# A change to a kernel

A Trainium2 kernel in raw Bass. Each change is traced through the code before it is run; then its result is given, and at the end why.

## The inputs

From the reference program:

~~~python
D_MODEL = 1024
BATCH = 1
SEQ = 256
DEPTH = 2
N_A_LAYERS = DEPTH // 2
N_B_LAYERS = DEPTH - N_A_LAYERS
GLA_HEADS = 4
GLA_KEY_DIM = D_MODEL // 2
GLA_VAL_DIM = D_MODEL
GLA_HK = GLA_KEY_DIM // GLA_HEADS
GLA_HV = GLA_VAL_DIM // GLA_HEADS
GLA_GATE_RANK = 16
GLA_GATE_NORM = 16.0
GLA_CHUNK = 64
A_PROJ = 2 * GLA_KEY_DIM + 2 * GLA_VAL_DIM + GLA_GATE_RANK
SWA_HEAD_DIM = 64
SWA_Q_HEADS = D_MODEL // SWA_HEAD_DIM
SWA_GROUP = 8
SWA_KV_HEADS = SWA_Q_HEADS // SWA_GROUP
WINDOW = 128
BLOCK = 128
KV_PROJ = 2 * SWA_KV_HEADS * SWA_HEAD_DIM
REL_BUCKETS = 32
REL_MAX_DIST = 128
D_FF = 4 * D_MODEL
EPS = 1e-6
NEG = -1e30
DEPTH_2 = 1
GRID_W = 64
HEAD_DIM_A = 128
N_Q_HEADS_A = 8
N_KV_HEADS_A = 2
ROPE_THETA = 10000.0
Q_BLOCK = 128
HEAD_DIM_B = 64
N_HEADS_PER_DIL = 4
DIL_PAIRS = ((128, 1), (512, 4), (2048, 16))
N_HEADS_B = N_HEADS_PER_DIL * len(DIL_PAIRS)
BAND_BLOCK = 64
N_REL_BUCKETS = 32
REL_MAX_DIST_2 = 1024
D_FF_2 = 4 * D_MODEL
D_PLE = 256
NORM_EPS = 1e-6
def setup_inputs(seed=0):
    out = dict(first_inputs(seed))
    for name, value in second_inputs(seed + 1).items():
        if name != "x":
            out[name + "_2"] = value
    return out
def setup_inputs(seed=0):
    import zlib
    import numpy as np
    out = dict(_drawn_inputs(seed))
    spreads = {}
    factors = {'a_onorm': 5.153,
     'kv_norm': 8.0,
     'b_sinks': 6.324,
     'ln_mlp': 3.58,
     'ln_final': 2.669,
     'norm_mix_g_2': 4.493,
     'b_gate_2': 8.0,
     'q_norm_g_2': 8.0,
     'k_norm_g_2': 8.0,
     'norm_ple_g_2': 62.84,
     'norm_mlp_g_2': 3.688}
    for name, (base, spread) in spreads.items():
        noise = np.random.default_rng([zlib.crc32(name.encode()), seed]).standard_normal(out[name].shape)
        drawn = base * np.exp(spread * noise) if base else spread * noise
        out[name] = __import__('jax').numpy.asarray(drawn.astype(out[name].dtype))
    for name, factor in factors.items():
        out[name] = (out[name] * factor).astype(out[name].dtype)
    return out
~~~

## The kernel

This version passes the check below. Parts that the changes do not touch are left out, as marked.

~~~python
from contextlib import ExitStack
import concourse.bass as bass
from concourse import mybir
import numpy as np
ALU = mybir.AluOpType
ACT = mybir.ActivationFunctionType
F32 = mybir.dt.float32
F32R = mybir.dt.float32r
I32 = mybir.dt.int32
AX = mybir.AxisListType.X
T, D, FF = 256, 1024, 4096
EPS = 1e-6
# ... lines 13 to 15 left out
    def then_inc(self, *a):
        return self
# ... lines 18 to 29 left out
        self.n, self.used, self.held, self.met, self.before = {}, {}, {}, {}, {}
# ... lines 31 to 34 left out
    def up(self, name, key=0, step=1):
        self.n[name] = self.n.get(name, 0) + step
        self.value[name, key] = (name, self.n[name])
        return self.sem(name), step
    def up_dma(self, name, key=0):
        return self.up("d_" + name, key, 16)
    def at(self, name, key=0):
        if not self.counted:
            return self.value.get((name, key), (name, 0))
        return self.value[name, key]
    def dma(self, name, key=0):
        return self.at("d_" + name, key)
    def due(self, who, *events):
        for name, v in events:
            if v and self.met.get((who, name), 0) < v:
                self.met[who, name] = v
                yield self.sem(name), v
# ... lines 52 to 72 left out
    def emptied(self, tile):
        return self.sem("ps%d_read" % (self.tile[tile][0] if tile in self.tile else 0)), 1
# ... lines 75 to 77 left out
    def empty(self, tile):
        b, n, _ = self.tile.get(tile, (0, 0, 0))
        return "ps%d_read" % b, n
# ... lines 81 to 94 left out
class Views:
    def __init__(self, S, A):
# ... lines 97 to 112 left out
        self.qt, self.kt, self.kd = M[:, 4096:5120], M[:, 5120:6144], M[:, 6144:7168]
# ... lines 114 to 182 left out
def tensor_program(pe, K, V):
# ... lines 184 to 197 left out
    def due(*events):
        return K.due("pe", *events)
# ... lines 200 to 240 left out
    def block(src, kt, n):
        j = turn["block"]
        turn["block"] += 1
        if not K.counted:
            K.blocks.append((src, kt, n))
        hi = V.hi[:, j % NS, 0:kt * n].rearrange("p (k n) -> p k n", k=kt)
        lo = V.lo[:, j % NS, 0:kt * n].rearrange("p (k n) -> p k n", k=kt)
        return j, hi, lo
    def gemm_a(name, w, c0, n, xT, ready, hook=None, after=None):
        kt = xT[0].shape[1]
        for f in range(0, n, 256):
            m = min(256, n - f)
            j, hi, lo = block(w[:, c0 + f:c0 + f + m], kt, m)
# ... lines 254 to 266 left out
            else:
                for i in range(0, m, 128):
                    mi = min(128, m - i)
                    t = weights_stand(b[0:mi, 2 * i:2 * i + 256], j, hi, lo, slice(i, i + mi), xT, range(kt), ready,
# ... lines 271 to 310 left out
    def gemm_b(name, w, c0, n, xT, ready, pairs=None, short=()):
        xT = xT if isinstance(xT[0], list) else [k_tiles(part) for part in xT]
        kt = len(xT[0])
        for f in range(0, n, 512):
            m = min(512, n - f)
            per = min(kt, SLOT // m)
            bs = acc_pair() if pairs is None else [2 * pairs, 2 * pairs + 1]
            bank = {}
            for k0 in range(0, kt, per):
                j, hi, lo = block(w[k0 * 128:(k0 + per) * 128, c0 + f:c0 + f + m], per, m)
                for c in range(2):
# ... lines 322 to 325 left out
                    t = weights_move(bank[c][:, 0:mc], j, hi, lo, slice(0, mc), xT, slice(c * 128, c * 128 + 128),
                                     range(k0, k0 + per), k0, ready, k0 == 0, k0 + per == kt)
                    if k0 + per == kt:
# ... lines 329 to 331 left out
                if k0 + per == kt:
# ... lines 333 to 337 left out
        K.value[name, key] = K.at("w_used", turn["block"] - 1)
# ... lines 339 to 414 left out
    def mlp(l, up, down, s, after):
# ... lines 416 to 419 left out
        def down_chunk(c4):
            up_parts = [k_tiles(part) for part in uT[c4 % 2]]
            for kk in range(2):
                k0 = c4 * 4 + kk * 2
                j, hi, lo = block(down[k0 * 128:k0 * 128 + 256, :], 2, D)
                for n in range(2):
                    for c in range(2):
                        if k0 == 0:
                            dn[n, c] = take(("dn", l, n, c), 2 * c + n)
                        t = weights_move(dn[n, c], j, hi, lo, slice(n * 512, n * 512 + 512), up_parts,
                                         slice(c * 128, c * 128 + 128), range(kk * 2, kk * 2 + 2), kk * 2,
# ... lines 431 to 433 left out
        def last_chunk(c4):
            blocks, up_parts = [], [k_tiles(part) for part in uT[c4 % 2]]
            for kk in range(2):
                k0 = c4 * 4 + kk * 2
                blocks.append(block(down[k0 * 128:k0 * 128 + 256, :], 2, D))
            for n, c in ((0, 0), (0, 1), (1, 0), (1, 1)):
# ... lines 440 to 442 left out
                for kk, (j, hi, lo) in enumerate(blocks):
                    t = weights_move(dn[n, c], j, hi, lo, nl, up_parts, sl, range(kk * 2, kk * 2 + 2), kk * 2,
                                     lambda k: K.at("u_lo", (l, 2 * c4 + 1)), False, kk == 1)
                    if (n, c) == (1, 1) and kk == 0:
# ... lines 447 to 472 left out
    kt_, qt, VV, AT = V.kt, V.qt, V.V, V.AT
# ... lines 474 to 518 left out
    def attn_gla():
        for h2 in range(2):
            tile = ("at", h2)
            b = take(tile, misc())
            for w in due(K.at("kt"), K.at("qt")):
# ... lines 524 to 534 left out
        for h in range(4):
            t = mm(b[:, h * 128:h * 128 + 128], V.kx[:, h, :, :].rearrange("p c t -> p (c t)"),
                   V.qx[:, h, :, :].rearrange("p c t -> p (c t)"), True, True)
        t.then_inc(*K.filled(("ax",)))
        b = take(("ac",), misc())
        for h2 in range(2):
            for c2 in range(2):
                for j in range(2):
                    a = (2 * h2 + j) * 256 + c2 * 128
                    n = (2 * h2 + c2) * 64
                    t = mm(b[64 * j:64 * j + 64, n:n + 64], V.kd[:, a:a + 64], qt[:, a + 64:a + 128], True, True)
        t.then_inc(*K.filled(("ac",)))
        yield
        for c2, h2 in ((0, 0), (1, 0), (0, 1), (1, 1)):
            tile = ("o", c2, h2)
            b = take(tile, misc())
            for w in due(K.empty(("at", 1)), K.empty(("ax",)), K.empty(("ac",)),
                         *[K.empty(("v", 512 * h2, c)) for c in range(2)]):
                pe.wait_ge(*w)
            for j in range(2):
                h = 2 * h2 + j
                out, cols = b[:, j * 256:j * 256 + 256], slice(h * 256, h * 256 + 256)
                t = mm(out, AT[:, h * 256 + c2 * 128:h * 256 + c2 * 128 + 128], VV[:, c2, cols], True, c2 == 0)
                if c2:
                    t = mm(out, V.AX[:, h * 128:h * 128 + 128], VV[:, 0, cols], False, True)
            t.then_inc(*K.filled(tile))
            if c2:
                yield
    attn = attn_gla()
    def k_and_v():
        yield from g
        yield from gemm_b(("v",), W, 1024, 1024, hT, h_ready(0))
    def gates_and_scores():
        yield from gates()
        yield
        for _ in range(3):
            next(attn)
            yield
    run_all((k_and_v(), 1), (gates_and_scores(), 1))
    gg = gemm_b(("gt",), W, 2048, 1024, hT, h_ready(0))
    for _ in range(6):
        next(gg)
        next(attn, None)
    next(gg)
    turn_parts("to", V.O, 0, K.at("gated", 0))
    run_all((gg, 1))
    last_use("hT_free", 1)
    project("pa", A["a_w_out"][0], 1, "to", lambda: turn_parts("to", V.O, 1, K.at("gated", 1)))
    mlp(0, A["w_up"][0], A["w_down"][0], 1, 2)
    last_use("mlp_end", 0)
    kvT, oT = yT, yT
    jq, hq, lq = block(A["b_w_q"][0][:, 0:256], 8, 256)
    jk, hk, lk = block(A["w_kv"], 8, 256)
    cols = [slice(0, 128), slice(128, 256)]
    q_bank = take(("q2",), 6)
    k_bank = take(("kk",), 7)
    def q_part(i, ks):
        return weights_stand(q_bank[:, 256 * i:256 * i + 256], jq, hq, lq, cols[i], hT, ks, h_ready(2),
                             i == 0 and ks[0] == 0, ks[-1] == 7)
    def kv_part(i, ks):
        return weights_stand((v_bank if i else k_bank)[:, 0:256], jk, hk, lk, cols[i], kvT, ks,
                             lambda k: K.empty(("nt", 2, k // 2)), ks[0] == 0, ks[-1] == 7)
    q_part(0, range(4))
    norm_rest(2)
    q_part(1, range(4))
    kv_part(0, range(4))
    v_bank = take(("vt",), 3)
    kv_part(1, range(4))
    q_part(0, range(4, 8))
    t = q_part(1, range(4, 8))
    t.then_inc(*K.filled(("q2",)))
    K.value["w_used", jq] = K.full(("q2",))
    rows_scale(2)
    kv_part(0, range(4, 8)).then_inc(*K.filled(("kk",)))
    kv_part(1, range(4, 8)).then_inc(*K.filled(("vt",)))
    K.value["w_used", jk] = K.full(("vt",))
    def q_ready(p):
        return K.empty(("q2",) if p < 2 else ("q", p))
    def scores(p):
        tile = ("sc", p)
# ... lines 615 to 621 stand in the diff
            mm(w_[:, j, 0:128], V.QT[r0:r0 + 64, p, 0:128], V.KT[r0:r0 + 64, kv, 0:128], True, True)
            t = mm(w_[:, j, 128:384], V.QT[r0:r0 + 64, p, 128:256], V.KT[r0:r0 + 64, kv, :], True, True)
        t.then_inc(*K.filled(tile))
    def turned(p):
        tile = ("pt", p)
        s = V.sw_s(p)
        take(tile, 6, 7)
        b = K.pair(tile, 384)
        for h in (1, 0):
            for w in due(K.at("sw_p", (p, h))):
                pe.wait_ge(*w)
            for n in range(3):
                t = tr(b[:, h, n * 128:n * 128 + 128], s[:, h, n * 128:n * 128 + 128])
        t.then_inc(*K.filled(tile))
    def values(p):
        tile = ("pv", p)
        v = V.sw_v(p)
        kv = p // 4
        w_ = take(tile, 2 + p % 2)[:, 0:256]
        for w in due(K.empty(("pt", p)), K.empty(("kv",))):
            pe.wait_ge(*w)
        v0, v1 = V.VW[:, 0, 64 * kv:64 * kv + 64], V.VW[:, 1, 64 * kv:64 * kv + 64]
        rows = [slice(0, 64), slice(64, 128)]
        for h in range(2):
            mm(w_[rows[h], 0:128], v0, v[:, h, 0:128], True, True)
        for h in range(2):
            mm(w_[rows[h], 128:256], v0, v[:, h, 128:256], True, False)
        for h in range(2):
            t = mm(w_[rows[h], 128:256], v1, v[:, h, 256:384], False, True)
        t.then_inc(*K.filled(tile))
    def v_turned():
        b = take(("kv",), 2)
        for w in due(K.empty(("vt",))):
            pe.wait_ge(*w)
        for c in range(2):
            t = tr(b[:, c * 128:c * 128 + 128], V.VT[:, c * 128:c * 128 + 128])
        t.then_inc(*K.filled(("kv",)))
    def window():
        scores(0)
        yield
        scores(1)
        v_turned()
        for i in range(1, 10):
            yield
            if i < 7:
                scores(i + 1)
            if i < 9:
                turned(i - 1)
            if i > 1:
                values(i - 2)
    def q_products():
        for f in (256, 512, 768):
            j, hi, lo = block(A["b_w_q"][0][:, f:f + 256], 8, 256)
            for i in range(2):
                tile = ("q", f // 128 + i)
                b = take(tile, 4 + i)
                t = weights_stand(b[:, 0:256], j, hi, lo, cols[i], hT, range(8), h_ready(2), True, True)
                t.then_inc(*K.filled(tile))
                yield
            K.value["w_used", j] = K.full(tile)
    def projection():
        w, o_parts = A["b_w_out"][0], [k_tiles(part) for part in oT]
        for k0, n in ((0, 0), (0, 1), (4, 0), (4, 1)):
            j, hi, lo = block(w[k0 * 128:k0 * 128 + 512, 512 * n:512 * n + 512], 4, 512)
            for c in range(2):
                tile = ("pr", n, c)
                if k0 == 0:
                    take(tile, 4 * (1 - n) + c)
                if (k0, n, c) == (4, 1, 1):
                    norm_early(3)
                t = weights_move(K.bank(tile), j, hi, lo, slice(0, 512), o_parts, slice(c * 128, c * 128 + 128),
                                 range(k0, k0 + 4), k0, lambda k: K.empty(("pv", k)), k0 == 0, k0 == 4)
                if k0:
                    t.then_inc(*K.filled(tile))
                elif c:
                    t.then_inc(*K.up("w_used", j))
                yield
            if k0:
                K.value["w_used", j] = K.full(("pr", n, 1))
    mix = window()
# ... lines 702 to 781 left out
    def fu_turned(h):
# ... lines 783 to 787 left out
        for kt in range(2):
            for c in range(2):
                t = tr(b[:, kt * 256 + c * 128:kt * 256 + c * 128 + 128],
                       s[:, c * 256 + kt * 128:c * 256 + kt * 128 + 128])
        t.then_inc(*K.filled(tile))
    def fu_values(h):
# ... lines 794 to 798 left out
        for kt in range(2):
            t = mm(b[:, 0:256], V.QA[:, kt, 1280 + (h // 4) * 128:1408 + (h // 4) * 128],
                   p[:, kt * 256:kt * 256 + 256], kt == 0, kt == 1)
# ... lines 802 to 913 left out
def vector_program(dve, K, V):
# ... lines 915 to 919 left out
    def due(*events):
        return K.due("dve", *events)
# ... lines 922 to 933 left out
    def lows_to(n):
        while block["lo"] < min(n, len(K.blocks)):
            j = block["lo"]
            block["lo"] += 1
            _, kt, m = K.blocks[j]
            r, h, l = V.raw[:, j % 3, 0:kt * m], V.hi[:, j % NS, 0:kt * m], V.lo[:, j % NS, 0:kt * m]
            half = kt * m // 2
# ... lines 941 to 959 left out
    def gemm_b(n, kt, evac):
        for f in range(0, n, 512):
            m = min(512, n - f)
            per = min(kt, SLOT // m)
            for k0 in range(0, kt, per):
                take()
                for c in range(2):
                    if k0 + per == kt:
# ... lines 968 to 1060 left out
    def mlp(l, s, after):
        state = {"n": 0, "late": []}
        def fill(n):
            tile = ("up", l, n // 2 * 2, n % 2 * 256)
# ... lines 1065 to 1084 left out
        def down_chunk():
            for kk in range(2):
# ... lines 1087 to 1122 left out
    bc, e1, qt, kt_, kd, O, AT = V.bc, V.e1, V.qt, V.kt, V.kd, V.O, V.AT
# ... lines 1124 to 1165 left out
    def gates():
# ... lines 1167 to 1212 left out
        tt(kt_, kt_, V.kT, ALU.mult).then_inc(*K.up("kt"))
# ... lines 1214 to 1229 left out
    def attn_gla():
        for h2 in range(2):
            tile = ("at", h2)
            for w in due(K.full(tile), K.at("at_zero"), K.dma("msk")):
                dve.wait_ge(*w)
            for n in range(4):
                t = dve.copy_predicated(AT[:, h2 * 512 + n * 128:h2 * 512 + n * 128 + 128], S["mask"][:, :],
                                        K.bank(tile)[:, n * 128:n * 128 + 128])
            t.then_inc(*K.emptied(tile))
        yield
        yield
        yield
        for c2, h2 in ((0, 0), (1, 0), (0, 1), (1, 1)):
            for w in due(K.empty(("o", c2, h2))):
                dve.wait_ge(*w)
            for j in range(2):
                h = 2 * h2 + j
                n = h * 2 + c2
                s = O[:, c2, h * 256:h * 256 + 256]
                for w in due(*([ev["sq"]] if "sq" in ev else [])):
                    dve.wait_ge(*w)
                ev["sq"] = step(dve.tensor_tensor_reduce(S["sq"][:, 0:256], s, s, 1.0, 0.0, ALU.mult, ALU.add,
                                                         st[:, 8 + n:9 + n]))
                K.value["o_ssq", 0] = ev["sq"]
            if c2:
                yield
        yield
        for w in due(K.at("o_rstd"), K.dma("bc", 3)):
            dve.wait_ge(*w)
        for h in range(4):
            for c in range(2):
                s = O[:, c, h * 256:h * 256 + 256]
                t = stt(s, s, st[:, 24 + h * 2 + c:25 + h * 2 + c], S["onorm"], ALU.mult, ALU.mult)
        ev["on"] = step(t)
        yield
    attn = attn_gla()
    def k_and_v():
        yield from g
        yield from gemm_b(1024, 8, lambda f, m, c: None)
    def gates_and_scores():
        yield from gates()
        yield
        for _ in range(3):
            next(attn)
            yield
    def gated(half):
        f = 512 * half
        for w in due(ev["on"], K.empty(("gt", f, 0)), K.empty(("gt", f, 1))):
            dve.wait_ge(*w)
        for c in range(2):
            s = O[:, c, f:f + 512]
            t = tt(s, s, V.GT[:, c, f:f + 512], ALU.mult)
        t.then_inc(*K.up("gated", half))
    run_all((k_and_v(), 1), (gates_and_scores(), 1))
    gg = gemm_b(1024, 8, ev_gate)
    for _ in range(6):
        next(gg)
        next(attn, None)
    gated(0)
    early()
    turn_parts("to", 0, None)
    next(gg)
    run_all((gg, 1))
    gated(1)
    project("pa", 1, lambda: turn_parts("to", 1, None))
    mlp(0, 1, 2)
    m_free = K.empty(("dn", 0, 1, 1))
    oT = yT
    kv_lows(0, 1)
    take()
    norm_rest(2)
    squares(2, *xs_free(2), *all_x(K, 2))
    kv_lows(2, 3)
    diagonals(2)
    for w in due(K.full(("rbt", 2))):
        dve.wait_ge(*w)
    dve.tensor_copy(RB[:, 0:256], K.bank(("rbt", 2))[:, 0:256]).then_inc(*K.emptied(("rbt", 2)))
    for w in due(K.full(("kk",)), m_free, *rb(2)):
        dve.wait_ge(*w)
    for g in range(2):
# ... lines 1310 to 1316 stand in the diff
    def soft(p):
        pp = K.pair(("sc", p), 384)
        s, c = V.sw_s(p), cc(p)
        for w in due(K.full(("sc", p)), K.dma("bias1", 7), *rb(2), *([K.full(("pt", p - 3))] if p >= 3 else [])):
            dve.wait_ge(*w)
        stt(s[:, :, 0:128], pp[:, :, 0:128], st[:, 6:7], V.BS[:, 2 * p:2 * p + 2, 128:256], ALU.mult, ALU.add)
        stt(s[:, :, 128:384], pp[:, :, 128:384], st[:, 7:8], V.BS[:, 2 * p:2 * p + 2, :], ALU.mult,
            ALU.add).then_inc(*K.emptied(("sc", p)))
        for w in due(K.empty(("sc", p))):
            dve.wait_ge(*w)
        dve.tensor_reduce(c[:, 0:2], s[:, :, 0:128], AX, ALU.max, negate=True)
        d = step(dve.tensor_reduce(c[:, 2:4], s[:, :, 128:384], AX, ALU.max, negate=True))
        nskb = S["nsink"][:, 2 * p:2 * p + 2].rearrange("p (a h) -> p a h", a=1).broadcast_to([128, 2, 2])
        for w in due(d, K.at("nsink")):
            dve.wait_ge(*w)
        tt(c[:, 4:8].rearrange("p (b h) -> p b h", b=2), c[:, 0:4].rearrange("p (b h) -> p b h", b=2), nskb,
           ALU.min).then_inc(*K.up("sw_max", p))
    def shares(p):
        s, c = V.sw_s(p), cc(p)
        for w in due(K.at("sw_exp", p)):
            dve.wait_ge(*w)
        d = step(tt(c[:, 20:24], c[:, 12:16], c[:, 16:20], ALU.add))
        for w in due(d):
            dve.wait_ge(*w)
        d = step(dve.reciprocal(c[:, 24:28], c[:, 20:24]))
        for w in due(d):
            dve.wait_ge(*w)
        for h in (1, 0):
            ts(s[:, h, 0:128], s[:, h, 0:128], c[:, 24 + h:25 + h], None, ALU.mult, None)
            ts(s[:, h, 128:384], s[:, h, 128:384], c[:, 26 + h:27 + h], None, ALU.mult, None).then_inc(
                *K.up("sw_p", (p, h)))
    def lows(p):
        for w in due(K.at("pv_hi", p)):
            dve.wait_ge(*w)
        tt(oT[1][:, p, :], K.bank(("pv", p))[:, 0:256], oT[0][:, p, :].bitcast(F32), ALU.subtract).then_inc(
# ... lines 1352 to 1362 stand in the diff
        for _ in range(n):
            yield
            take()
            yield
    mix = window()
    for _ in halves(3):
        next(mix)
    at = 0
    for _ in halves(4):
        next(mix, None)
        at += 1
        if at == 8:
            norm_early(3)
        if at > 4:
            n, c = (at - 5) // 2, (at - 5) % 2
            add_x(("pr", n, c), n, c)
        if at == 6:
            early()
    mlp(1, 3, 4)
    products_a = gemm_b(1536, 8, lambda f, m, c: None)
    next(products_a)
    norm_rest(4)
    next(products_a)
    early()
    squares("4a", *xs_free(4), *all_x(K, 4))
    for w in due(K.at("rstd", "4a"), K.dma("lnf"), K.full(("nt", 4, 3))):
        dve.wait_ge(*w)
    for c in range(2):
        for n in range(2):
            sl = slice(n * 512, n * 512 + 512)
            t = stt(x[:, c, sl], x[:, c, sl], st[:, 32 + c:33 + c], M[:, n * 512:n * 512 + 512], ALU.mult, ALU.mult)
    t.then_inc(*K.up("x_lnf"))
    squares("4b", K.at("x_lnf"))
    run_all((products_a, 1))
    diagonals(4)
    rows_scale(4)
    def ev_k(f):
        tile = ("kb", f)
        for w in due(K.full(tile), K.at("x_lnf"), *rb(4)):
            dve.wait_ge(*w)
        tt(M[:, 1536 + 2 * f:2048 + 2 * f], K.bank(tile), RB[:, :], ALU.mult).then_inc(*K.emptied(tile))
    def ev_q(f):
        tile = ("qb", f)
        for w in due(K.full(tile), K.at("x_lnf"), *rb(4)):
            dve.wait_ge(*w)
        stt(M[:, 2 * f:2 * f + 512], K.bank(tile), 0.125, RB[:, :], ALU.mult, ALU.mult).then_inc(*K.emptied(tile))
    def rope():
        s = st[:, 32:64]
        for c in range(2):
            X = V.QA[:, c, 0:1280]
            X3 = X.rearrange("p (h d) -> p h d", d=128)
            yield
            for w in due(K.at("ro_sq", c)):
                dve.wait_ge(*w)
            dve.tensor_reduce(s[:, 0:10], V.RT.rearrange("p (h d) -> p h d", d=128), AX, ALU.add).then_inc(
                *K.up("ro_ssq", c))
            yield
            x5 = X.rearrange("p (h a b d) -> p h a b d", a=2, b=2, d=32)
            r5 = V.RT.rearrange("p (h a b d) -> p h a b d", a=2, b=2, d=32)
            def turn(h, sin, cos):
                sn = sin[:, c, :].rearrange("p (a b d) -> p a b d", a=2, b=2)
                n = h.stop - h.start
                for bb in range(2):
                    for aa in range(2):
                        w_ = sn[:, aa:aa + 1, bb, :].broadcast_to([128, n, 32])
                        t = tt(r5[:, h, aa, bb, :], x5[:, h, aa, 1 - bb, :], w_, ALU.mult)
                d = step(t)
                for w in due(d):
                    dve.wait_ge(*w)
                return step(tt(X3[:, h, :], X3[:, h, :], cos[:, c:c + 1, :].broadcast_to([128, n, 128]), ALU.mult))
            for w in due(K.at("tables"), K.at("ro_ssq", c)):
                dve.wait_ge(*w)
            turn(slice(0, 8), S["sinq"], S["cosq"])
            yield
            for w in due(K.at("ro_rstd", c), K.dma("bc", 3), K.dma("rope", 3)):
                dve.wait_ge(*w)
            for h in (8, 9):
                t = stt(X3[:, h, :], X3[:, h, :], s[:, 20 + h:21 + h], S["kg"], ALU.mult, ALU.mult)
            d = step(t)
            for w in due(d):
# ... lines 1443 to 1663 left out
def scalar_program(act, K, V):
# ... lines 1665 to 1669 left out
    def due(*events):
        return K.due("act", *events)
# ... lines 1672 to 1679 left out
    def highs_to(n):
        while block["hi"] < min(n, len(K.blocks)):
            j = block["hi"]
            block["hi"] += 1
            _, kt, m = K.blocks[j]
            for w in due(K.dma("w%d" % (j % 3), j), *([K.at("w_used", j - NS)] if j >= NS else [])):
                act.wait_ge(*w)
            copy(V.hi[:, j % NS, 0:kt * m], V.raw[:, j % 3, 0:kt * m]).then_inc(*K.up("w_hi", j))
# ... lines 1688 to 1703 left out
    def gemm_b(n, kt, evac):
        for f in range(0, n, 512):
            m = min(512, n - f)
            per = min(kt, SLOT // m)
            for k0 in range(0, kt, per):
                take()
                for c in range(2):
                    if k0 + per == kt:
# ... lines 1712 to 1776 left out
            tile = ("up", l, n // 2 * 2, n % 2 * 256)
# ... lines 1778 to 1816 left out
    def gates():
# ... lines 1818 to 1831 left out
        actf(V.kt, bc, ACT.Exp, scale=-1.0).then_inc(*K.up("g_ek"))
# ... lines 1833 to 1930 left out
    def window():
        for i in range(11):
# ... lines 1933 to 1940 left out
            if i == 0:
                for w in due(K.full(("kv",)), K.at("rstd", 2)):
                    act.wait_ge(*w)
                for c in range(2):
                    t = copy(V.VW[:, c, :], K.bank(("kv",))[:, c * 128:c * 128 + 128], scale=st[:, 4 + c:5 + c])
                t.then_inc(*K.emptied(("kv",)))
# ... lines 1947 to 2156 left out
    def due(*events):
        return K.due("pool", *events)
# ... lines 2159 to 2274 left out
    for c, at in ((0, 54), (1, 44)):
# ... lines 2276 to 2278 left out
def sync_program(sp, K, V):
    A, S, M = V.A, V.S, V.M
    state = {"block": 0}
    def due(*events):
        return K.due("sp", *events)
# ... lines 2284 to 2287 left out
    def weights_to(n):
        while state["block"] < min(n, len(K.blocks)):
            j = state["block"]
            state["block"] += 1
            src, kt, m = K.blocks[j]
            for w in due(*([K.at("w_lo", j - 3)] if j >= 3 else [])):
                sp.wait_ge(*w)
            dst = V.raw[:, j % 3, 0:kt * m].rearrange("p (k n) -> p k n", k=kt)
# ... lines 2296 to 2393 left out
        K = Marks(nc, ctx, banks)
# ... lines 2395 to 2401 left out
        K.counted = True
# ... lines 2403 to 2465 left out
~~~

## The check

Each version is built for the chip and then run in the instruction-level simulator with its race detector on. The run must end, and the outputs must be finite and agree with the reference within bounds. A version can fail by a data race, a semaphore race, a deadlock, NaN or inf, wrong values, a read of memory that it has not written, or a refusal by the build. The simulator fills memory that was never written with NaN and refuses most reads of bytes that still belong to an earlier tile.

## Change 1, to the kernel above

~~~diff
--- before.py
+++ after.py
@@ -615,7 +615,7 @@
         take(tile, 0, 1)
         kv = p // 4
         w_ = K.pair(tile, 384)
-        for w in due(q_ready(p), K.empty(("kk",))):
+        for w in due(q_ready(p), K.empty(("kk",)) if kv else K.at("kt_first")):
             pe.wait_ge(*w)
         for j in range(2):
             r0 = 64 * j
@@ -1310,7 +1310,7 @@
         for half in range(2):
             t = tt(V.KT[64 * half:64 * half + 64, g, :], K.bank(("kk",))[64 * g:64 * g + 64, 0:256],
                    RB[64 * g:64 * g + 64, 0:256], ALU.mult)
-    t.then_inc(*K.emptied(("kk",)))
+        t.then_inc(*(K.emptied(("kk",)) if g else K.up("kt_first")))
     take()
     def cc(p):
         return S["cc"][:, 32 * (p % 3):32 * (p % 3) + 32]
@@ -1352,11 +1352,13 @@
             *K.emptied(("pv", p)))
     def window():
         for i in range(11):
+            if i == 1:
+                shares(0)
             if i < 8:
                 soft(i)
             if 3 <= i:
                 lows(i - 3)
-            if 0 < i < 9:
+            if 1 < i < 9:
                 shares(i - 1)
             yield
     def halves(n):
~~~

### Trace

1. The hunks.
 - Hunk 1 (PE, `scores`): for `kv` = 0 the wait `K.empty(("kk",))` becomes `K.at("kt_first")`; `kv` = 1 keeps the old one. It guards reads of `V.KT[:, kv, :]`.
 - Hunk 2 (DVE): the increment moves into the `g` loop. `g` = 0 raises new semaphore `kt_first`; `g` = 1 raises the read semaphore of bank 7.
 - Hunk 3 (DVE `window`): `shares(0)` moves ahead of `soft(1)`; the later guard becomes `1 < i < 9`.

2. Does `kt_first` cover the bytes that `scores(0..3)` read? `kv = p // 4` gives 0 for p = 0..3. The reads are `V.KT[r0:r0 + 64, kv, 0:128]` and `V.KT[r0:r0 + 64, kv, :]`, r0 = 0 and 64. Trip `g` = 0 writes `V.KT[0:64, 0, :]` and `V.KT[64:128, 0, :]`, and `t` is the half = 1 instruction when the increment is attached. The increment rides on the engine instruction; the Trainium skill's PSUM page says such an update fires on completion, and that the VectorE queue is strict FIFO. The half = 0 write stands ahead in that queue. All 128 partitions of group 0 are covered.

3. Does `g` = 1 clash with `scores(0)`? DVE then writes `V.KT[:, 1, :]`, while PE reads index 1 of no `KT` row until p = 4. For p = 4..7 the conditional keeps `K.empty(("kk",))`, raised by the second `g` = 1 instruction. In PSUM, DVE reads bank 7 (`k_bank = take(("kk",), 7)`), while PE writes banks 0 and 1 by `take(tile, 0, 1)`. Different banks, so no collision.

4. Did the dropped wait protect anything else on PE? Bank 7 is next taken by `turned(0)` through `take(tile, 6, 7)`. The body of `take` is left out; its wait for the former tile cannot be read. What the printed lines do show is that `turned(0)` waits for `K.at("sw_p", (0, 1))`. That comes from `shares(0)`, which stands on the same DVE queue behind the `g` = 1 reads of bank 7. So the bank is read before PE transposes into it, through the semaphore chain as well.

5. Counts. `emptied` is called for `kk` once, at `g` = 1, as before, so bank 7's count is unchanged. `kt_first` is raised once, giving `("kt_first", 1)`. In the uncounted pass `at` returns `(name, 0)` by `self.value.get` while the key is not stored, and `due` skips a zero. In the counted pass the key `("kt_first", 0)` exists, because `up` defaults to key 0. One producer and one waiting engine: no other increment can meet the wait. Semaphore creation and the total are in lines left out.

6. Do `shares` calls occur exactly once? i = 0: `soft(0)`. i = 1: `shares(0)`, `soft(1)`, then `1 < 1` is false. i = 2: `soft(2)`, `shares(1)`. i = 5: `soft(5)`, `lows(2)`, `shares(4)`. i = 8: `lows(5)`, `shares(7)`. i = 9, 10: `lows` only. `sw_p` is still raised for p = 0..7 in order, so each keyed value remains right.

7. Could `shares(0)` before `soft(1)` deadlock? DVE waits for `sw_exp` 0, which needs `sw_max` 0, raised at the end of `soft(0)`. ACT's i = 0 work also includes a wait for `K.full(("kv",))`. PE fills that in `v_turned`, after `scores(1)`, which reuses banks 0 and 1. Those are freed by the emptying increment in `soft(0)`, not by `soft(1)`. `v_turned` takes bank 2 and needs `vt` emptied. So even if ACT's exponent follows the copy, the chain does not reach `soft(1)`. The first PE work that needs `soft(1)` is `scores(2)`. ACT's lines 1933 to 1940, which hold the exponent, are left out; no printed edge leads from it to `scores(2)`.

8. Buffers under the new order. `cc` gives offsets 0 for p = 0 and 32 for p = 1, so `soft(1)` does not touch `c` of 0. `soft(3)` reuses offset 0 at i = 3, after `shares(0)`. `soft(p)` for p ≥ 3 waits for `K.full(("pt", p - 3))`, so `sw_s` reuse is still held.

9. Did `shares(0)` rely on a wait in `soft(1)`? The bias, `rb(2)` and `nsink` waits are met in `soft(0)`. `shares` itself reads ACT's `c[:, 12:20]` and `s` after `K.at("sw_exp", p)`, and its RAW steps keep `due(d)`. Operands are unchanged, so no engine rule is newly touched.

10. Weighing. No fault was found. The riskiest new access is PE's read of `V.KT[:, 0, :]` while DVE still writes group 1, closed by the increment on the last `g` = 0 write and by disjoint bytes. Remaining doubt lies in ACT's unprinted order and the semaphore total. The forecast is a pass.

Verdict before the run: it passes the check (chance of passing: 88 in 100).

### Result

The version passed the check. It also gave the right result on a Trainium2 chip.

## Why change 1 passed

A near version deadlocked:

~~~text
DeadlockException: Deadlock detected!
simulate(): machine quiescent with 9 timeline(s) still parked — deadlock:
  Core 0: PE waits for DVE, DVE waits for PE.
  Core 0: PE is stuck at I-428 (EventSemaphore, just before kernel.py:206): kt (Sem128) is 1 and must be >= 2. DVE I-6360 (TensorTensor, kernel.py:923) would add 1, but comes 229 instructions after I-6002, where DVE is stuck.
  Core 0: DVE is stuck at I-6002 (EventSemaphore, just before kernel.py:1236): ps5_full (Sem102) is 4 and must be >= 5. PE I-432 (Matmult, kernel.py:206) would add 1, but comes 4 instructions after I-428, where PE is stuck; 18 more instructions would add to it.
[cut]
~~~

From that version to this one:

~~~diff
--- before.py
+++ after.py
@@ -616,5 +616,5 @@
         kv = p // 4
         w_ = K.pair(tile, 384)
-        for w in due(q_ready(p), K.empty(("kk",)) if kv else K.at("kt")):
+        for w in due(q_ready(p), K.empty(("kk",)) if kv else K.at("kt_first")):
             pe.wait_ge(*w)
         for j in range(2):
@@ -1311,5 +1311,5 @@
             t = tt(V.KT[64 * half:64 * half + 64, g, :], K.bank(("kk",))[64 * g:64 * g + 64, 0:256],
                    RB[64 * g:64 * g + 64, 0:256], ALU.mult)
-        t.then_inc(*(K.emptied(("kk",)) if g else K.up("kt")))
+        t.then_inc(*(K.emptied(("kk",)) if g else K.up("kt_first")))
     take()
     def cc(p):
~~~

The easiest break was the new signal's name. `up` keeps one counter per name and overwrites `self.value[name, key]`, with key 0 by default; in the counted pass `at` returns the stored value, which is the one left by the uncounted pass until `up` is called again for that name and key. DVE's `gates` already raises `kt` by `tt(kt_, kt_, V.kT, ALU.mult).then_inc(*K.up("kt"))`, and PE's `attn_gla` waits on `K.at("kt")`.

The near version raised `kt` again at `g` = 0, so the stored value became 2 for the early wait too. Its message shows this: PE I-428 finds `kt` at 1 and needs 2; the missing increment is DVE I-6360, 229 instructions after I-6002, where DVE waits for `ps5_full` 5. PE I-432, 4 instructions behind I-428, would raise that. I-428 is likely the GLA score wait.

`K.up("kt_first")` has its own counter: its value is 1, and `kt` stays at 1 for the earlier wait. The early release itself holds because scores 0 to 3 use `kv` = 0, both halves of which are written before the increment, while `kv` = 1 keeps `K.empty(("kk",))`. The deciding rule comes from the code; the message confirms the cycle.

The trace in hindsight. The forecast was right. Step 5 decided it: `kt_first` is raised once, by one producer, so its value is 1. Step 2 showed that the increment covers both halves of group 0. Step 5 did not compare the new name with `kt`, which is where the near version broke.

Step 7 left ACT's order at i = 0 open, and step 5 the semaphore total; both rest on left-out lines, as does the body of `take` in step 4. The pass settles that the build accepted the extra semaphore and that this schedule ends without deadlock, in the simulator and with the right result on the chip.

To carry over. When a change adds a signal to a builder that keeps one counter and one last value per name and key, search for earlier uses of that name: one reused with the same key can raise the value an earlier wait demands and close a cycle.
